# A change to a kernel

A Trainium2 kernel in raw Bass. Each change is traced through the code before it is run; then its result is given, and at the end why.

## The inputs

From the reference program:

~~~python
D_MODEL = 1024
BATCH = 1
SEQ = 1024
DEPTH = 1
GRID_W = 64
CTX_LEN = 256
CHUNK = 128
GMLP_HEADS = 4
GMLP_W = D_MODEL // 2
GMLP_DH = GMLP_W // GMLP_HEADS
MLSTM_HEADS = 4
MLSTM_W = D_MODEL // 2
MLSTM_DH = MLSTM_W // MLSTM_HEADS
D_MIX = GMLP_W + MLSTM_W
CONV_W = 3
N_EXPERTS = 16
EC_FACTOR = 2
D_EXPERT = 2 * D_MODEL
EPS = 1e-6
U_COL = 0
VG_COL = GMLP_W
Q_COL = 2 * GMLP_W
O_COL = Q_COL + MLSTM_W
K_COL = O_COL + MLSTM_W
PROJ_W = K_COL + 2 * MLSTM_W + 4 * MLSTM_HEADS
kernel_name = 'hybrid_gmlp_mlstm_expert_choice_dit_block'
_drawn_inputs = setup_inputs
def setup_inputs(seed: int = 0) -> dict:
    key = jax.random.key(seed)
    ks = jax.random.split(key, 22)
    nrm = lambda k, shape, s: jax.random.normal(k, shape, jnp.float32) * s
    f_bias = jnp.linspace(3.0, 6.0, MLSTM_HEADS, dtype=jnp.float32)
    return {
        'x': nrm(ks[0], (BATCH, SEQ, D_MODEL), 1.0),
        'c': nrm(ks[1], (BATCH, D_MODEL), 1.0),
        'ctx': nrm(ks[2], (BATCH, CTX_LEN, D_MODEL), 1.0),
        'c_ctx': nrm(ks[3], (D_MODEL,), 1.0),
        'w_mod': nrm(ks[4], (DEPTH, D_MODEL, 6 * D_MODEL), 0.5 * D_MODEL ** -0.5),
        'b_mod': nrm(ks[5], (DEPTH, 6 * D_MODEL), 0.02),
        'norm_mix_g': 1.0 + nrm(ks[6], (DEPTH, D_MODEL), 0.02),
        'w_in': nrm(ks[7], (DEPTH, D_MODEL, PROJ_W), D_MODEL ** -0.5),
        'conv_q': nrm(ks[8], (DEPTH, CONV_W, MLSTM_W), CONV_W ** -0.5),
        'conv_k': nrm(ks[9], (DEPTH, CONV_W, MLSTM_W), CONV_W ** -0.5),
        'b_igate': nrm(ks[10], (DEPTH, 2, MLSTM_HEADS), 0.1),
        'b_fgate': f_bias + nrm(ks[11], (DEPTH, 2, MLSTM_HEADS), 0.1),
        'gmlp_ws': nrm(ks[12], (DEPTH, GMLP_HEADS, CHUNK, CHUNK), CHUNK ** -0.5),
        'gmlp_bs': 1.0 + nrm(ks[13], (DEPTH, GMLP_HEADS, CHUNK), 0.02),
        'mlstm_norm_g': 1.0 + nrm(ks[14], (DEPTH, MLSTM_W), 0.02),
        'w_out': nrm(ks[15], (DEPTH, D_MIX, D_MODEL), D_MIX ** -0.5),
        'norm_ffn_g': 1.0 + nrm(ks[16], (DEPTH, D_MODEL), 0.02),
        'w_router': nrm(ks[17], (DEPTH, D_MODEL, N_EXPERTS), D_MODEL ** -0.5),
        'w_gate_e': nrm(ks[18], (DEPTH, N_EXPERTS, D_MODEL, D_EXPERT), D_MODEL ** -0.5),
        'w_up_e': nrm(ks[19], (DEPTH, N_EXPERTS, D_MODEL, D_EXPERT), D_MODEL ** -0.5),
        'w_down_e': nrm(ks[20], (DEPTH, N_EXPERTS, D_EXPERT, D_MODEL), D_EXPERT ** -0.5),
        'final_g': 1.0 + nrm(ks[21], (D_MODEL,), 0.02),
    }
def setup_inputs(seed=0):
    import zlib
    import numpy as np
    out = dict(_drawn_inputs(seed))
    spreads = {}
    factors = {'ctx': 16.374,
     'norm_mix_g': 7.75,
     'b_igate': 64.0,
     'gmlp_bs': 8.0,
     'mlstm_norm_g': 8.0,
     'norm_ffn_g': 8.0,
     'final_g': 7.372}
    for name, (base, spread) in spreads.items():
        noise = np.random.default_rng([zlib.crc32(name.encode()), seed]).standard_normal(out[name].shape)
        drawn = base * np.exp(spread * noise) if base else spread * noise
        out[name] = jnp.asarray(drawn.astype(out[name].dtype))
    for name, factor in factors.items():
        out[name] = (out[name] * factor).astype(out[name].dtype)
    return out
~~~

## The kernel

This version passes the check below. Parts that the changes do not touch are left out, as marked.

~~~python
import math
from contextlib import ExitStack
import concourse.bass as bass
from concourse import mybir
ALU = mybir.AluOpType
ACT = mybir.ActivationFunctionType
AX = mybir.AxisListType
F32 = mybir.dt.float32
F32R = mybir.dt.float32r
BF16 = mybir.dt.bfloat16
U32 = mybir.dt.uint32
P = 128
EPS = 1e-6
MASKED = -1e30
def hybrid_block(nc, x, c, ctx, c_ctx, w_mod, b_mod, norm_mix_g, w_in, conv_q, conv_k, b_igate, b_fgate,
                 gmlp_ws, gmlp_bs, mlstm_norm_g, w_out, norm_ffn_g, w_router, w_gate_e, w_up_e,
                 w_down_e, final_g, out, ffn_in, stream, modrows):
    D = x.shape[2]
    T = x.shape[1]
    TC = ctx.shape[1]
    KT = D // P
    NT = T // P
    NTC = TC // P
    NE = w_router.shape[2]
    CAP = 2 * T // NE
    H = gmlp_ws.shape[1]
    W = H * P
# ... lines 28 to 33 left out
    assert CAP == P and W == 512 and D == 1024 and H == 4
# ... lines 35 to 39 left out
    Q0, O0, K0 = 2 * W, 3 * W, 4 * W
    V0, G0 = K0 + W, K0 + 2 * W
    MODC = 6 * D // W
    MOD_A = 2 * D // W
    MOD_B = MODC - MOD_A
    MSLOT = 2
    MOD_ORDER = [0, 2, 1, 3]
    PIECES = [(("mod", i), n % 2) for n, i in enumerate(MOD_ORDER)]
# ... lines 48 to 54 stand in the diff
    ESLOT = 4
    GUC = DE // W
    DK = KT * W // D
    DC = DE // P // DK
    EC = 2 * GUC + DC
    assert EC % ESLOT == 0 and MOD_A == 4 and MOD_B == 8
    es = ExitStack()
    with es:
        def sb(st, name, shape, dt=F32):
            return st.enter_context(nc.sbuf_tensor(name, shape, dt))
        def sem(name):
            return es.enter_context(nc.semaphore(name))
        ring = sb(es, "ring", [P, MSLOT, KT, W])
        ident = sb(es, "ident", [P, P])
        ones = sb(es, "ones", [P, P])
        epsc = sb(es, "epsc", [P, 1])
        vcol = sb(es, "vcol", [P, P])
        scol = sb(es, "scol", [P, KT, 2])
        mod = sb(es, "mod", [P, 2 * KT, 2])
# ... lines 74 to 76 left out
        idx_f = sb(es, "idx_f", [P, NE])
        idx_u = sb(es, "idx_u", [P, NE], U32)
        gatec = sb(es, "gatec", [P, NE])
# ... lines 80 to 82 left out
        ymT = sb(mx, "ymT", [P, H, T])
        xs = ymT[:, :, :].rearrange("p h t -> p (h t)").rearrange("p (s d) -> p s d", s=4)
        macc = ymT[:, :, :].rearrange("p h t -> p (h t)").rearrange("p (i n) -> p i n", i=MOD_B)
        m2 = ExitStack()
        identb = sb(m2, "identb", [P, P], BF16)
        maskb = sb(m2, "maskb", [P, 2, H, P], BF16)
        zrow = sb(m2, "zrow", [ROWS, TC])
        rowU = sb(m2, "rowU", [ROWS, TA])
        rowF = sb(m2, "rowF", [ROWS, TA])
        rowB = sb(m2, "rowB", [ROWS, TA])
        rowM = sb(m2, "rowM", [ROWS, TA])
        mprev = sb(m2, "mprev", [ROWS, NB + 1])
        mprev_t = sb(m2, "mprev_t", [ROWS, NB])
        mend_t = sb(m2, "mend_t", [ROWS, NB])
        decay = sb(m2, "decay", [ROWS, NB])
        decb = sb(m2, "decb", [P, 2 * H, NB])
        colU = sb(m2, "colU", [P, NT, ROWS])
        colE = sb(m2, "colE", [P, NT, ROWS])
        colW = sb(m2, "colW", [P, NB + 1, ROWS])
        bns = sb(m2, "bns", [P, NT, H, 6])
        mv = sb(m2, "mv", [P, NT, H, 2])
        mvg = sb(m2, "mvg", [P, NT, 2])
        rsd = sb(m2, "rsd", [P, NT, H])
        floorc = sb(m2, "floorc", [ROWS, 1])
        kT = sb(m2, "kT", [P, H, T])
        kTc = sb(m2, "kTc", [P, H, TC])
        vt = sb(m2, "vt", [P, NTC + NT, H, V1])
# ... lines 110 to 127 stand in the diff
        st = sb(ml, "st", [P, 2, H, P])
        qs = sb(ml, "qs", [P, 2, H, P])
        vw = sb(ml, "vw", [P, 2, H, V1])
        den = sb(ml, "den", [P, 2, 3, H])
        ml.close()
        m2.close()
# ... lines 134 to 137 left out
        wr = sb(op, "wr", [P, KT, NE])
        xr = sb(op, "xr", [P, 2, D])
        x2 = sb(op, "x2", [P, 2, D])
        h2 = sb(op, "h2", [P, 2, D])
        h2T = sb(op, "h2T", [P, 2, KT, P])
# ... lines 143 to 148 stand in the diff
        topi = sb(op, "topi", [64, CAP], U32)
        topf = sb(op, "topf", [64, 2, CAP])
        topc = sb(op, "topc", [P, 2, 2, 32])
        topm = sb(op, "topm", [P, NE])
# ... lines 153 to 158 left out
        wh = sb(es, "wh", [P, 4, KT * W // 2], F32R)
        wl = sb(es, "wl", [P, 4, KT * W // 2], F32R)
        hidh = sb(es, "hidh", [P, DE // P, P], F32R)
        hidl = sb(es, "hidl", [P, DE // P, P], F32R)
        ring2 = sb(es, "ring2", [P, ESLOT - MSLOT, KT, W])
        sil = sb(es, "sil", [P, 2, W])
        hid = sb(es, "hid", [P, 2, W])
# ... lines 166 to 168 left out
        ps = es.enter_context(nc.psum_tensor("ps", [P, 8, 512], F32))
# ... lines 170 to 178 left out
        x_in = [sem(f"x_in{i}") for i in range(4)]
# ... lines 180 to 184 left out
        macc_in = sem("macc_in")
        macc_ready = sem("macc_ready")
        modb_done = sem("modb_done")
        modb_ready = sem("modb_ready")
        modrows_out = sem("modrows_out")
# ... lines 190 to 195 left out
        xt_ready = sem("xt_ready")
# ... lines 197 to 204 left out
        pj_done = sem("pj_done")
        pj_free = sem("pj_free")
# ... lines 207 to 211 left out
        q_ready = sem("q_ready")
# ... lines 213 to 224 left out
        s_free = sem("s_free")
# ... lines 226 to 254 left out
        x2_ready = sem("x2_ready")
        ss2_ready = sem("ss2_ready")
        h2_ready = sem("h2_ready")
        x2_out = [sem(f"x2_out{i}") for i in range(2)]
        h2_out = [sem(f"h2_out{i}") for i in range(2)]
# ... lines 260 to 265 stand in the diff
        aff_t = sem("aff_t")
        top_ready = sem("top_ready")
        top_t = sem("top_t")
        idx_ready = sem("idx_ready")
        fg_in = sem("fg_in")
        e_in = [sem(f"e_in{i}") for i in range(ESLOT)]
        hi_done = sem("hi_done")
        lo_done = sem("lo_done")
        mm_done = sem("mm_done")
# ... lines 275 to 293 left out
            def link(ins):
                n[0] += 1
                ins.then_inc(s, 1)
                eng.wait_ge(s, n[0])
# ... lines 298 to 300 left out
        whv = [wh[:, i, :] for i in range(4)]
        wlv = [wl[:, i, :] for i in range(4)]
        finv = ring2[:, :, :, :].rearrange("p s k n -> p (s k n)").rearrange("p (t d) -> p t d", t=NT)
        def eview(m):
            i = m // 2 % ESLOT
            v = (ring[:, i] if i < MSLOT else ring2[:, i - MSLOT]).rearrange("p k n -> p (k n)")
            n = KT * W // 2
            return v[:, m % 2 * n:(m % 2 + 1) * n]
        def landed_piece(eng, piece):
            eng.wait_ge(piece_in[SLOT[piece]], 16 * TURN[piece])
        mrow = kT[:, :, 0:W]
        VROW = {}
        at = 0
        for name, n in (("b_mod", 6 * KT), ("c", KT), ("c_ctx", KT), ("mix_g", KT),
                        ("conv_q", 3 * H), ("conv_k", 3 * H), ("mlstm_g", H)):
            VROW[name] = at
# ... lines 317 to 320 left out
        HALF = 512
        NH2 = T // HALF
        GROUPS = [("g", 0, 0)] + [("g", 1, h) for h in range(NH2)]
        for ct in range(H):
# ... lines 325 to 331 stand in the diff
                    "u": ("in", 0), "o": ("in", O0), "q": ("in", Q0)}
        def block_of(d, j):
            if j == 0:
                return 0, TC
            c0 = j - 1 if d == 0 else NT - j
            return TC + c0 * P, TC + (c0 + 1) * P
# ... lines 338 to 341 left out
        START = "t0 t1 t2 t3 r0 t4 t5 c0 r1 t6 t7 c1 r2 t8 t9 c2 r3 c3".split()
        STEPS = [(j, d) for j in range(NT) for d in range(2)]
        NS = len(STEPS)
# ... lines 345 to 348 left out
        ORDER = [chunk(s) for s in range(NT, NS)]
# ... lines 350 to 352 left out
        def _(pool):
            link = chain(pool, pool_step)
            for t in range(4):
                src = cf[t * P:(t + 1) * P, :] if t < NTC else xf[(t - NTC) * P:(t - NTC + 1) * P, :]
                pool.dma_start(xs[:, t, :], src).then_inc(x_in[t], 16)
            link(pool.memset(ident[:], 0.0))
            link(pool.affine_select(out=ident[:], in_=ident[:], compare_op=ALU.not_equal, fill=1.0, base=0,
# ... lines 360 to 362 left out
            pool.tensor_copy(identb[:], ident[:])
# ... lines 364 to 376 left out
            link(pool.memset(wg[:], 0.0))
# ... lines 378 to 382 left out
            for n in range(4):
                src = w_in[0][:, G0 + H * n:G0 + H * (n + 1)].rearrange("(k p) n -> p k n", p=P)
                pool.dma_start(wg[:, :, 32 * n:32 * n + H], src).then_inc(gates_in, 16)
                b = (b_igate, b_fgate)[n // 2][0, n % 2].rearrange("(h a) -> h a", a=1)
                pool.dma_start(gbias[32 * n:32 * n + H, :], b).then_inc(gates_in, 16)
            pool.dma_start(bsb[:], gmlp_bs[0].partition_broadcast(P)).then_inc(bs_in, 16)
# ... lines 389 to 403 stand in the diff
                    last = pool.affine_select(out=sel[:, H * d + h], in_=sel[:, H * d + h],
                                              compare_op=ALU.not_equal, fill=1.0, base=-(32 * d + h),
# ... lines 406 to 411 stand in the diff
                                (a2row, modrows[:, 2 * D:3 * D], s2_in), (sq, norm_ffn_g, s2_in),
                                (g2row, modrows[:, 3 * D:4 * D], g2_in)):
                pool.dma_start(dst[:], src[0].partition_broadcast(P)).then_inc(s, 16)
            for t in range(NT):
                if t >= 2:
                    pool.wait_ge(x2_ready, t - 1)
                pool.dma_start(xr[:, t % 2, :], xf[ORDER[t] * P:(ORDER[t] + 1) * P, :]).then_inc(xr_in[t % 2], 16)
            pool.wait_ge(g2_in, 16)
            pool.wait_ge(idx_ready, 1)
            pool.dma_start(fgrow[:], final_g.partition_broadcast(P)).then_inc(fg_in, 16)
            for i in range(2):
                pool.wait_ge(h2_out[i], 16 * (NT // 2))
                pool.wait_ge(x2_out[i], 16 * (NT // 2))
# ... lines 425 to 440 left out
            with pool.Fori(1, NE - 1) as e:
# ... lines 442 to 446 left out
            scatter(NE - 2)
            pool.wait_ge(added, 16 * (NE - 1))
            scatter(NE - 1)
            pool.wait_ge(added, 16 * NE)
# ... lines 451 to 457 stand in the diff
                        sp.wait_ge(moda_done, MOD_ORDER.index(i0) + 1)
                    elif k0 == "mod":
                        sp.wait_ge(macc_ready, i0 - MOD_A + 1)
                    else:
                        sp.wait_ge(pj_done, 1 + max(g for g, v in enumerate(GROUPS) if PIECE_OF.get(v[0]) == (k0, i0)))
                src = {"mod": lambda: wmod[:, :, c0 * W:(c0 + 1) * W], "in": lambda: win[:, :, c0:c0 + W],
                       "out": lambda: wout[:, :, c0 * W:(c0 + 1) * W]}[kind]()
                sp.dma_start(ring[:, slot], src).then_inc(piece_in[slot], 16)
                before[slot] = kind, c0
            def eslot(m):
                return ring[:, m] if m < MSLOT else ring2[:, m - MSLOT]
            def load(e, m):
                if m < 2 * GUC:
                    w, c0 = (w_gate_e, w_up_e)[m % 2], m // 2 * W
                    src = w[0][e, :, c0:c0 + W].rearrange("(k p) n -> p k n", p=P)
                    dst = eslot(m % ESLOT)
                else:
                    r0 = (m - 2 * GUC) * DK * P
                    src = w_down_e[0][e, r0:r0 + DK * P, :].rearrange("(k p) n -> p k n", p=P)
                    dst = eslot(m % ESLOT).rearrange("p k n -> p (k n)").rearrange("p (k n) -> p k n", k=DK)
                sp.dma_start(dst, src).then_inc(e_in[m % ESLOT], 16)
            for m in range(EC):
                if m < MSLOT:
                    sp.wait_ge(op_done, NT)
                elif m < ESLOT:
                    sp.wait_ge(ym_ready, NT)
                else:
                    sp.wait_ge(lo_done, 2 * (m - ESLOT + 1))
                load(0, m)
            with sp.Fori(1, NE) as e:
                for m in range(EC):
                    sp.wait_ge(lo_done, e * (2 * EC) + 2 * (m - ESLOT + 1))
                    load(e, m)
            sp.wait_ge(lo_done, 2 * EC * NE)
            sp.wait_ge(added, 16 * NE)
            for t in range(NT):
                sp.dma_start(finv[:, t, :], stream[t * P:(t + 1) * P, :]).then_inc(fin_in[t], 16)
            for t in range(NT):
                sp.wait_ge(fin_ready, t + 1)
                sp.dma_start(out[0][t * P:(t + 1) * P, :], finv[:, t, :]).then_inc(out_in, 16)
            sp.wait_ge(out_in, 16 * NT)
        @block.scalar
        def _(act):
# ... lines 501 to 504 left out
            for name, v in rows.items():
                n = v.shape[0] // P
                act.dma_start(vecs[VROW[name]:VROW[name] + n, :], v.rearrange("(r p) -> r p", p=P)).then_inc(vecs_in, 16)
# ... lines 508 to 513 left out
            def norm_copy(t):
                act.wait_ge(xt_ready, t + 1)
                dst = hcT[:, :, t * P:(t + 1) * P] if t < NTC else hT[:, :, (t - NTC) * P:(t - NTC + 1) * P]
                b = 2 * (t % 2)
                act.activation(dst, two(b, b + 2).rearrange("p (k t) -> p k t", k=KT), ACT.Copy).then_inc(xt_free, 1)
            for t in range(NTC + NT):
                act.wait_ge(x_in[t % 4], 16 * (t // 4 + 1))
# ... lines 521 to 523 left out
                act.activation(stat[:, 1, t:t + 1], stat[:, 0, t:t + 1], ACT.Sqrt, bias=epsc[:],
                               scale=1.0 / D).then_inc(ss_ready, 1)
# ... lines 526 to 528 left out
            act.wait_ge(xt_free, NTC + NT)
            for half in range(2):
                act.wait_ge(moda_ready, 2 * half + 2)
                for src, cond in ((hcT, 1), (hT, 0)):
                    for k in range(half * KT // 2 + 1, (half + 1) * KT // 2, 2):
                        act.activation(src[:, k], src[:, k], ACT.Identity, scale=amix[:, k, cond:cond + 1],
                                       bias=mod[:, k, cond:cond + 1]).then_inc(h_odd, 1)
            act.wait_ge(ws_t, 1)
            act.activation(wsT[:], ps[:, 6, :].rearrange("p (h q) -> p h q", h=H), ACT.Copy).then_inc(wsT_ready, 1)
            def take(g, dst, src, f=ACT.Copy):
                act.wait_ge(pj_done, g + 1)
                act.activation(dst, src, f).then_inc(pj_free, 1)
            act.wait_ge(gates_in, 8 * 16)
            for kind, blk, h in GROUPS[0:1 + NH2]:
                g = GAT[kind, blk, h]
                a, n = (0, TC) if blk == 0 else (TC + h * HALF, HALF)
                act.wait_ge(pj_done, g + 1)
                act.activation(rowU[:, a:a + n], ps[0:ROWS, g % 4, 0:n], ACT.Identity, bias=gbias[0:ROWS, :])
                act.activation(rowF[:, a:a + n], ps[64:64 + ROWS, g % 4, 0:n], ACT.Identity,
                               bias=gbias[64:64 + ROWS, :]).then_inc(pj_free, 1)
# ... lines 549 to 551 left out
            for ct in range(H):
                if ct >= 1:
                    act.wait_ge(convk_done, ct)
                g = GAT["kc", ct, 0]
                take(g, rawc[:, 1:1 + TC], ps[:, g % 4, 0:TC])
                for h in range(NH2):
                    g = GAT["k", ct, h]
                    take(g, raw[:, 1 + h * HALF:1 + (h + 1) * HALF], ps[:, g % 4, :])
                if ct >= 1:
                    act.activation(kTc[:, ct - 1], kTc[:, ct - 1], ACT.Silu)
                    act.activation(kT[:, ct - 1], kT[:, ct - 1], ACT.Silu).then_inc(k_ready, 1)
# ... lines 563 to 565 left out
            for n in range(NTC + NT):
                g = GAT[("vc", n, 0) if n < NTC else ("v", n - NTC, 0)]
# ... lines 568 to 571 left out
            act.activation(rowB[:, TC:TA], rowB[:, TC:TA], ACT.Exp, scale=-1.0, bias=floorc[:]).then_inc(rowe_ready, 1)
            act.wait_ge(roww_ready, 1)
            act.activation(rowU[:], rowU[:], ACT.Exp).then_inc(rowe_ready, 1)
            for n in range(NT):
                g = GAT["vg", n, 0]
                take(g, vg[:, n, :], ps[:, g % 4, :], ACT.Gelu_apprx_tanh)
            for ct in range(H):
                for h in range(NH2):
                    g = GAT["u", ct, h]
                    take(g, ygT[:, ct, h * HALF:(h + 1) * HALF], ps[:, g % 4, :], ACT.Gelu_apprx_tanh)
# ... lines 582 to 596 stand in the diff
                    act.wait_ge(convq_done, ct)
                for h in range(NH2):
                    g = GAT["q", ct, h]
                    take(g, raw[:, 1 + h * HALF:1 + (h + 1) * HALF], ps[:, g % 4, :])
                if ct >= 1:
# ... lines 602 to 607 stand in the diff
            act.wait_ge(colU_ready, 1)
            for s in range(NS + 4):
                if s < NS:
                    d, c0 = STEPS[s][1], chunk(s)
# ... lines 612 to 614 left out
                    for h in range(H):
                        last = act.activation(et[:, s % 2, h], ps[:, 2, h * P:(h + 1) * P], ACT.Exp,
                                              bias=colU[:, c0, 32 * d + h:32 * d + h + 1])
                    last.then_inc(e_done, 1)
                    if s < NSU:
# ... lines 620 to 623 left out
                        act.activation(kt[:, s % 2], ps[:, 0, :].rearrange("p (h d) -> p h d", h=H),
                                       ACT.Copy).then_inc(kt_c, 1)
# ... lines 626 to 632 left out
                if NT <= s - 3 < NS:
# ... lines 634 to 636 left out
                    for h in range(H):
                        last = act.activation(hs[:, c1, h], hs[:, c1, h], ACT.Identity, scale=rsd[:, c1, h:h + 1],
# ... lines 639 to 644 left out
                    act.activation(rsd[:, c1], mv[:, c1, :, 1], ACT.Sqrt, bias=epsc[:]).then_inc(hroot_ready, 1)
            def feature_copy(t):
                act.wait_ge(h2_t, t + 1)
                if t >= 2:
# ... lines 649 to 654 stand in the diff
                if t >= 1:
                    act.wait_ge(ss2_ready, t)
                else:
                    act.wait_ge(a2_ready, 1)
                link(act.activation(sq[:], x2[:, t % 2, :], ACT.Square, accum_out=stat[:, 0, t:t + 1]))
                act.activation(stat[:, 1, t:t + 1], stat[:, 0, t:t + 1], ACT.Sqrt, bias=epsc[:],
                               scale=1.0 / D).then_inc(ss2_ready, 1)
                if t >= 1:
# ... lines 663 to 687 stand in the diff
                        if not first or q >= 2:
                            act.wait_ge(hid_done, e * GUC + q - 1)
                        act.activation(sil[:, q % 2], ps[:, 2 * (q % 2), :], ACT.Silu).then_inc(sil_done, 1)
                    if m % 4 == 1 and 9 <= m < 4 * GUC + 6:
                        q = (m - 9) // 4
                        act.wait_ge(hid_t, e * GUC + q + 1)
                        act.activation(hidh[:, 4 * q:4 * q + 4], ps[:, 4, :].rearrange("p (k t) -> p k t", k=4),
# ... lines 695 to 700 stand in the diff
            with act.Fori(1, NE - 1) as e:
                expert(e, False, False)
            expert(NE - 1, False, True)
            for t in range(NT):
# ... lines 705 to 707 left out
                else:
                    act.wait_ge(hid_done, NE * GUC)
                link(act.activation(sil[:].rearrange("p a n -> p (a n)"), finv[:, t, :], ACT.Square,
                                    accum_out=stat[:, 0, t:t + 1]))
                act.activation(stat[:, 1, t:t + 1], stat[:, 0, t:t + 1], ACT.Sqrt, bias=epsc[:],
                               scale=1.0 / D).then_inc(froot_ready, 1)
        @block.tensor
        def _(pe):
            def mm(o, l, r, start, stop):
                return pe.matmul(o, l, r, start=start, stop=stop)
            pe.wait_ge(consts_in, 1)
            pe.wait_ge(vecs_in, 16 * 7)
            pe.transpose(ps[:, 4, 0:NVEC], vecs[0:NVEC, :], ident[0:NVEC, 0:NVEC]).then_inc(vec_t, 1)
            def token_tile(t):
# ... lines 722 to 724 left out
                for k in range(KT):
                    last = pe.transpose(ps[:, 2 * (t % 2) + k // 4, k % 4 * P:(k % 4 + 1) * P],
                                        xs[:, t % 4, k * P:(k + 1) * P], ident[:])
                last.then_inc(xt_ready, 1)
            def mod_rows(n):
                piece = "mod", MOD_ORDER[n]
# ... lines 731 to 754 left out
            pe.wait_ge(xt_free, NTC + NT)
# ... lines 756 to 758 left out
            def group(g):
                kind, i, h = GROUPS[g]
                if g >= 4:
                    pe.wait_ge(pj_free, g - 3)
                o = ps[:, g % 4, :]
                if kind == "g":
                    src, a, n = (hcT, 0, TC) if i == 0 else (hT, h * HALF, HALF)
                    for k in range(KT):
                        features_ready(k, min(i, 1))
                        last = mm(o[:, 0:n], wg[:, k, :], src[:, k, a:a + n], k == 0, k == KT - 1)
                    last.then_inc(pj_done, 1)
                    return
                piece = PIECE_OF[kind]
                w = ring[:, SLOT[piece]]
                first = GROUPS[g - 1][0] == "g" or PIECE_OF[GROUPS[g - 1][0]] != PIECE_OF[kind]
                if first:
                    landed_piece(pe, piece)
                for k in range(KT):
                    if kind in ("vc", "v", "vg"):
                        src = hcT if kind == "vc" else hT
                        last = mm(o, src[:, k, i * P:(i + 1) * P], w[:, k, :], k == 0, k == KT - 1)
                    elif kind == "kc":
                        last = mm(o[:, 0:TC], w[:, k, i * P:(i + 1) * P], hcT[:, k, :], k == 0, k == KT - 1)
                    else:
                        last = mm(o, w[:, k, i * P:(i + 1) * P], hT[:, k, h * HALF:(h + 1) * HALF],
                                  k == 0, k == KT - 1)
                last.then_inc(pj_done, 1)
            for g in range(GAT["vg", 0, 0]):
                group(g)
            pe.wait_ge(rowU_ready, 1)
            for n in range(NT):
                last = pe.transpose(ps[:, 4, n * ROWS:(n + 1) * ROWS], rowU[:, TC + n * P:TC + (n + 1) * P],
                                    ident[0:ROWS, 0:ROWS])
            last.then_inc(colU_t, 1)
            for g in range(GAT["vg", 0, 0], GAT["q", 0, 0]):
                group(g)
                i = g - GAT["u", 0, 0]
                if 0 <= i < MOD_B:
                    pe.wait_ge(macc_ready, i + 1)
                    if i >= 3:
                        pe.wait_ge(modb_ready, i - 2)
                    mm(ps[0:1, 5 + i % 3, :], ones[:, 0:1], macc[:, i, :], True, True).then_inc(modb_done, 1)
            pe.wait_ge(vln_ready, 1)
            pe.wait_ge(modb_ready, MOD_B)
            pe.wait_ge(wsT_ready, 1)
            for n in range(NT):
                if n >= 2:
                    pe.wait_ge(s_free, n - 1)
                for h in range(H):
                    last = mm(ps[:, 6 + n % 2, h * P:(h + 1) * P], vg[:, n, h * P:(h + 1) * P], wsT[:, h], True, True)
# ... lines 809 to 811 left out
            for n in range(NT):
                pe.transpose(ps[:, 4, n * ROWS:(n + 1) * ROWS], rowB[:, TC + n * P:TC + (n + 1) * P],
                             ident[0:ROWS, 0:ROWS])
            for n in range(NTC + NT):
# ... lines 816 to 828 stand in the diff
            for n in range(NTC):
                for h in range(H):
                    last = pe.transpose(ps[:, 2 * n, h * P:(h + 1) * P], kTc[:, h, n * P:(n + 1) * P], ident[:])
                last.then_inc(ckt_t, 1)
            pe.wait_ge(ckt_c, NTC)
            for d in range(2):
                pe.wait_ge(cvw_done, d + 1)
                for h in range(H):
                    o = ps[:, CTXBANKS[d][h // 2], h % 2 * V1:(h % 2 + 1) * V1]
                    for n in range(NTC):
                        last = mm(o, kt[:, n, h], vw[:, n, h], n == 0, n == NTC - 1)
                last.then_inc(cst_done, 1)
            def front(s):
                d, c0 = STEPS[s][1], chunk(s)
                a, b = c0 * P, (c0 + 1) * P
                if s >= 1:
                    pe.wait_ge(e_done, s)
                mm(ps[:, 2, :], identb[:], maskb[:, d].rearrange("p h t -> p (h t)"), True, False)
                for h in range(H):
                    last = mm(ps[:, 2, h * P:(h + 1) * P], sel[0:ROWS, H * d + h], rowM[:, TC + a:TC + b],
# ... lines 849 to 853 left out
                for h in range(H):
                    mm(ps[:, 3, h * P:(h + 1) * P], sel[0:ROWS, H * d + h], rowF[:, TC + a:TC + b], True, True)
                for h in range(H):
                    last = mm(ps[:, 1, h * P:(h + 1) * P], kT[:, h, a:b], qT[:, h, a:b], True, True)
# ... lines 858 to 866 left out
            def back(s):
                d, c0 = STEPS[s][1], chunk(s)
# ... lines 869 to 889 left out
            pe.wait_ge(q_ready, H)
# ... lines 891 to 893 left out
            for s in range(NS + 3):
# ... lines 895 to 898 left out
                if NT <= s - 3:
# ... lines 900 to 903 left out
                    for h in range(H):
                        last = pe.transpose(ps[:, 7, h * P:(h + 1) * P], hs[:, chunk(s - 3), h], ident[:])
                    last.then_inc(hn_t, 1)
            def y_tile(k, t):
                src = ygT if k < H else ymT
# ... lines 909 to 911 left out
            def out_projection(t):
# ... lines 913 to 918 left out
                for n in range(2):
                    for k in range(KT):
                        last = mm(ps[:, 2 * (t % 2) + n, :], y_tile(k, ORDER[t]), ring[:, SLOT["out", n], k, :],
                                  k == 0, k == KT - 1)
                last.then_inc(op_done, 1)
            def to_features(t):
# ... lines 925 to 927 left out
                for k in range(KT):
                    last = pe.transpose(ps[:, 4 + k // 4, k % 4 * P:(k % 4 + 1) * P],
                                        h2[:, t % 2, k * P:(k + 1) * P], ident[:])
                last.then_inc(h2_t, 1)
            def route(t):
                pe.wait_ge(h2_c, t + 1)
# ... lines 934 to 941 stand in the diff
                    out_projection(t)
# ... lines 943 to 948 stand in the diff
            last.then_inc(aff_t, 1)
            pe.wait_ge(top_ready, 1)
            for i in range(2):
                last = pe.transpose(ps[:, 2, 64 * i:64 * (i + 1)], topf[:, i], ident[0:64, 0:64])
            last.then_inc(top_t, 1)
            def mm3(o, lh, ll, rh, rl, start, stop):
                mm(o, ll, rh, start, False)
                mm(o, lh, rl, False, False)
                return mm(o, lh, rh, False, stop)
            def features(e, r):
                pe.wait_ge(xe_in, e * 16 + 16)
                if isinstance(e, int) and e == 0 and r == 0:
                    pe.wait_ge(idx_ready, 1)
# ... lines 962 to 964 left out
                for k in range(hk):
                    last = pe.transpose(ps[:, 7, k * P:(k + 1) * P], xe[:, (r * hk + k) * P:(r * hk + k + 1) * P],
                                        ident[:])
                last.then_inc(xe_t, 1)
            def expert(e, first, last_one):
                pe.wait_ge(xel_done, 2 * e + 2)
                for m in range(2 * EC):
                    pe.wait_ge(lo_done, e * (2 * EC) + m + 1)
                    pm, hf = m // 2, m % 2
                    if pm < 2 * GUC:
                        q = pm // 2
                        if pm % 2 == 0 and hf == 0 and (not first or q >= 2):
                            pe.wait_ge(hid_done, e * GUC + q - 1)
                        o = ps[:, 2 * (q % 2) + pm % 2, :]
                        for kk in range(KT // 2):
                            k = hf * (KT // 2) + kk
                            last = mm3(o, xeh[:, k], xel[:, k], whv[m % 4][:, kk * W:(kk + 1) * W],
                                       wlv[m % 4][:, kk * W:(kk + 1) * W], k == 0, k == KT - 1)
                    else:
                        if m == 4 * GUC and not first:
# ... lines 985 to 994 left out
                    last.then_inc(mm_done, 1)
# ... lines 996 to 1012 left out
        def _(dve):
            link = chain(dve, dve_step)
            dve.wait_ge(vec_t, 1)
            dve.tensor_copy(vcol[:, 0:NVEC], ps[:, 4, 0:NVEC]).then_inc(vcol_ready, 1)
# ... lines 1017 to 1045 left out
            dve.wait_ge(xt_free, NTC + NT)
# ... lines 1047 to 1060 left out
            dve.wait_ge(pj_free, 1 + NH2)
# ... lines 1062 to 1108 left out
            for ct in range(H):
                dve.wait_ge(pj_free, GAT["k", ct, NH2 - 1] + 1)
                link(conv(kTc[:, ct], rawc, TC, VROW["conv_k"], ct))
                conv(kT[:, ct], raw, T, VROW["conv_k"], ct).then_inc(convk_done, 1)
            dve.wait_ge(macc_in, 16)
# ... lines 1114 to 1118 left out
            dve.tensor_tensor(lat(rowU), lat(rowU), per_block(mend_t), ALU.subtract).then_inc(roww_ready, 1)
            for n in range(NT):
# ... lines 1121 to 1123 left out
                dve.wait_ge(pj_free, GAT["vg", n, 0] + 1)
# ... lines 1125 to 1135 left out
            for i in range(MOD_B):
                dve.wait_ge(modb_done, i + 1)
                last = dve.tensor_copy(macc[0:1, i, :], ps[0:1, 5 + i % 3, :]).then_inc(modb_ready, 1)
            dve.wait_ge(bs_in, 16)
            dve.wait_ge(pj_free, GAT["u", H - 1, NH2 - 1] + 1)
            for n in range(NT):
# ... lines 1142 to 1145 left out
                dve.tensor_tensor(yv, yv, tmp, ALU.mult).then_inc(s_free, 1)
# ... lines 1147 to 1150 left out
            for ct in range(H):
                dve.wait_ge(pj_free, GAT["q", ct, NH2 - 1] + 1)
                conv(qT[:, ct], raw, T, VROW["conv_q"], ct).then_inc(convq_done, 1)
# ... lines 1154 to 1174 left out
            def close_step(s):
                d, c0 = STEPS[s][1], chunk(s)
# ... lines 1177 to 1208 left out
            for s in range(NS + 4):
                if s < NS:
                    d, c0 = STEPS[s][1], chunk(s)
                    if s < NSU:
                        if s >= 2:
                            dve.wait_ge(su_done, s - 1)
                        weigh(vw[:, s % 2], NTC + c0, d).then_inc(vw_done, 1)
# ... lines 1216 to 1235 left out
                if NT <= s - 4 < NS:
                    n, c1 = s - 4 - NT, chunk(s - 4)
                    dve.wait_ge(hn_t, n + 1)
                    yv = ymT[:, :, c1 * P:(c1 + 1) * P]
                    dve.tensor_tensor(yv, yv, ps[:, 7, :].rearrange("p (h t) -> p h t", h=H),
                                      ALU.mult).then_inc(ym_ready, 1)
            def normed(t):
                dve.wait_ge(ss2_ready, t + 1)
                link(dve.reciprocal(stat[:, 2, t:t + 1], stat[:, 1, t:t + 1]))
                if t >= 2:
                    dve.wait_ge(h2_out[t % 2], 16 * (t // 2))
# ... lines 1247 to 1255 left out
            for t in range(NT):
                dve.wait_ge(op_done, t + 1)
                if t >= 2:
                    dve.wait_ge(x2_out[t % 2], 16 * (t // 2))
                dve.tensor_tensor(x2[:, t % 2], two(2 * (t % 2), 2 * (t % 2) + 2), grow[:], ALU.mult).then_inc(op_free, 1)
                dve.wait_ge(xr_in[t % 2], 16 * (t // 2 + 1))
                dve.wait_ge(op_free, t + 1)
                dve.tensor_tensor(x2[:, t % 2], x2[:, t % 2], xr[:, t % 2], ALU.add).then_inc(x2_ready, 1)
# ... lines 1264 to 1271 stand in the diff
                              ALU.subtract).then_inc(ex_arg, 1)
            dve.wait_ge(ex_done, 1)
            link(dve.tensor_reduce(srt[:, 1, :], eaff[:], AX.X, ALU.add))
            link(dve.reciprocal(srt[:, 1, :], srt[:, 1, :]))
            for q in range(2):
                n = slice(q * NT // 2, (q + 1) * NT // 2)
                last = dve.tensor_tensor(aff[:, :, q, 0:NE], eaff[:, n],
                                         srt[:, 1, n].unsqueeze(2).to_broadcast([P, NT // 2, NE]), ALU.mult)
# ... lines 1280 to 1297 left out
            ia, ib, va, vb = (topc[:, i, q, 0:NE] for i in range(2) for q in range(2))
            dve.tensor_tensor(gatec[:], va, vb, ALU.max)
            dve.tensor_tensor(topm[:], va, vb, ALU.is_ge)
            link(dve.tensor_tensor(idx_f[:], ia, ib, ALU.subtract))
            link(dve.tensor_tensor(idx_f[:], idx_f[:], topm[:], ALU.mult))
            link(dve.tensor_tensor(idx_u[:], idx_f[:], ib, ALU.add))
            dve.nop().then_inc(idx_ready, 1)
            def gather_index(e):
                dve.tensor_copy(idx_e[:, 0:1], idx_u[:, bass.ds(e, 1)]).then_inc(idxg_ready, 1)
            def features_low(e, r):
                hk = KT // 2
                dve.wait_ge(xeh_done, 2 * e + r + 1)
                dve.tensor_tensor(xel[:, r * hk:(r + 1) * hk], ps[:, 7, :].rearrange("p (k t) -> p k t", k=hk),
                                  xeh[:, r * hk:(r + 1) * hk].bitcast(F32), ALU.subtract).then_inc(xel_done, 1)
            def weighted(e, loop):
# ... lines 1313 to 1315 left out
                link2(dve.tensor_copy(gate_e[:, 0:1], gatec[:, bass.ds(e, 1)]), e)
                dve.wait_ge(mm_done, e * (2 * EC) + 2 * EC)
                dve.scalar_tensor_tensor(out=yw[:], in0=two(5, 7), scalar=gate_e[:, 0:1], in1=g2row[:],
                                         op0=ALU.mult, op1=ALU.mult).then_inc(yw_done, 1)
# ... lines 1320 to 1329 stand in the diff
                        dve.wait_ge(xe_in, e * 16 + 16)
                        gather_index(e + 1)
                    if m % 4 == 3 and 7 <= m < 4 * GUC + 4:
                        q = (m - 7) // 4
                        dve.wait_ge(sil_done, e * GUC + q + 1)
                        if not first or q >= 2:
# ... lines 1336 to 1338 left out
                    if m % 4 == 1 and 9 <= m < 4 * GUC + 6:
                        q = (m - 9) // 4
                        dve.wait_ge(hidh_done, e * GUC + q + 1)
                        dve.tensor_tensor(hidl[:, 4 * q:4 * q + 4], ps[:, 4, :].rearrange("p (k t) -> p k t", k=4),
                                          hidh[:, 4 * q:4 * q + 4].bitcast(F32), ALU.subtract).then_inc(hidl_done, 1)
                    if not last_one and m in (21, 23):
# ... lines 1345 to 1350 stand in the diff
            expert(1, False, False, True)
            with dve.Fori(2, NE - 1) as e:
                expert(e, False, False)
            expert(NE - 1, False, True)
            weighted(NE - 1, True)
# ... lines 1356 to 1361 left out
_INS = ['x', 'c', 'ctx', 'c_ctx', 'w_mod', 'b_mod', 'norm_mix_g', 'w_in', 'conv_q', 'conv_k', 'b_igate', 'b_fgate',
        'gmlp_ws', 'gmlp_bs', 'mlstm_norm_g', 'w_out', 'norm_ffn_g', 'w_router', 'w_gate_e', 'w_up_e', 'w_down_e',
        'final_g']
def kernel(**inputs):
# ... lines 1366 to 1370 left out
    for name in _INS:
        a = np.ascontiguousarray(inputs[name])
        arrays[f"in_{name}"] = a
        args.append(nc.dram_tensor(f"in_{name}", a.shape, mybir.dt.from_np(a.dtype), kind="ExternalInput").ap())
    shape = inputs["x"].shape
    out = nc.dram_tensor("out_0", shape, F32, kind="ExternalOutput").ap()
    ffn_in = nc.dram_tensor("ffn_in", shape[1:], F32, kind="Internal").ap()
    stream = nc.dram_tensor("stream", shape[1:], F32, kind="Internal").ap()
    modrows = nc.dram_tensor("modrows", (1, 4 * shape[2]), F32, kind="Internal").ap()
    hybrid_block(nc, *args, out, ffn_in, stream, modrows)
    r = run_bass_kernel_spmd(nc, [arrays], core_ids=[0])
    return r.results[0]["out_0"]
~~~

## The check

Each version is built for the chip and then run in the instruction-level simulator with its race detector on. The run must end, and the outputs must be finite and agree with the reference within bounds. A version can fail by a data race, a semaphore race, a deadlock, NaN or inf, wrong values, a read of memory that it has not written, or a refusal by the build. The simulator fills memory that was never written with NaN and refuses most reads of bytes that still belong to an earlier tile.

## Change 1, to the kernel above

~~~diff
--- before.py
+++ after.py
@@ -48,7 +48,7 @@
     PIECES += [(("in", K0), 0), (("in", V0), 1)]
     PIECES += [(("mod", MOD_A + i), 0) for i in range(4)] + [(("in", W), 0)]
     PIECES += [(("mod", MOD_A + i), 1) for i in (4, 5)] + [(("in", 0), 1)]
-    PIECES += [(("mod", MOD_A + i), 0) for i in (6, 7)] + [(("in", O0), 0), (("in", Q0), 1)]
+    PIECES += [(("mod", MOD_A + i), 0) for i in (6, 7)] + [(("in", Q0), 0), (("in", O0), 1)]
     PIECES += [(("out", 0), 0), (("out", 1), 1)]
     SLOT = dict(PIECES)
     TURN = {p: sum(s == q for _, q in PIECES[:n + 1]) for n, (p, s) in enumerate(PIECES)}
@@ -110,18 +110,18 @@
         qv = sb(m2, "qv", [P, H * T])
         qT = qv[:, :].rearrange("p (h t) -> p h t", h=H)
         vg = qv[:, :].rearrange("p (n w) -> p n w", n=NT)
+        wg = sb(m2, "wg", [P, KT, P])
+        sel = wg[:, 0:2 * H]
         pj = ExitStack()
         hT = sb(pj, "hT", [P, KT, T])
         raw = sb(pj, "raw", [P, T + 2])
         rawc = sb(pj, "rawc", [P, TC + 2])
-        wg = sb(pj, "wg", [P, KT, P])
         gbias = sb(pj, "gbias", [P, 1])
         wsT = sb(pj, "wsT", [P, H, P])
         bsb = sb(pj, "bsb", [P, H, P])
         pj.close()
         ml = ExitStack()
         hs = sb(ml, "hs", [P, NT, H, P])
-        sel = sb(ml, "sel", [P, 2 * H, P])
         state = sb(ml, "state", [P, 2, H, V1])
         kt = sb(ml, "kt", [P, 2, H, P])
         et = sb(ml, "et", [P, 2, H, P])
@@ -143,6 +143,7 @@
         sq = sb(op, "sq", [P, D])
         aff = sb(op, "aff", [P, NT // 2, 2, 32])
         eaff = sb(op, "eaff", [P, NT, NE])
+        lgT = sb(op, "lgT", [NE, NT, P])
         srt = sb(op, "srt", [P, 2, NT])
         affT = sb(op, "affT", [64, T // 2])
         topv = sb(op, "topv", [64, CAP])
@@ -260,6 +261,8 @@
         h2_t = sem("h2_t")
         h2_c = sem("h2_c")
         rt_done = sem("rt_done")
+        lg_c = sem("lg_c")
+        lg_t = sem("lg_t")
         ex_arg = sem("ex_arg")
         ex_done = sem("ex_done")
         aff_ready = sem("aff_ready")
@@ -325,7 +328,7 @@
             GROUPS += [("kc", ct, 0)] + [("k", ct, h) for h in range(NH2)]
         GROUPS += [("vc", n, 0) for n in range(NTC)] + [("v", n, 0) for n in range(NT)]
         GROUPS += [("vg", n, 0) for n in range(NT)]
-        for kind in "uoq":
+        for kind in "uqo":
             GROUPS += [(kind, ct, h) for ct in range(H) for h in range(NH2)]
         GAT = {g: n for n, g in enumerate(GROUPS)}
         PIECE_OF = {"kc": ("in", K0), "k": ("in", K0), "vc": ("in", V0), "v": ("in", V0), "vg": ("in", W),
@@ -389,15 +392,7 @@
             for t in range(4, NTC + NT):
                 pool.wait_ge(xt_ready, t - 3)
                 pool.dma_start(xs[:, t % 4, :], xf[(t - NTC) * P:(t - NTC + 1) * P, :]).then_inc(x_in[t % 4], 16)
-            pool.wait_ge(xt_ready, NTC + NT)
-            link(pool.memset(macc[:], 0.0))
-            pool.dma_start(macc[0:1].rearrange("p i n -> p (i n)"),
-                           b_mod[0:1, MOD_A * W:MODC * W]).then_inc(macc_in, 16)
-            pool.wait_ge(modb_ready, MOD_B)
-            pool.dma_start(modrows, macc[0:1].rearrange("p i n -> p (i n)")).then_inc(modrows_out, 16)
-            pool.wait_ge(pj_done, len(GROUPS))
-            pool.wait_ge(q_ready, H)
-            pool.wait_ge(s_free, NT)
+            pool.wait_ge(pj_done, 1 + NH2)
             link(pool.memset(sel[:], 0.0))
             for d in range(2):
                 for h in range(H):
@@ -406,6 +401,12 @@
                                               pattern=[[0, P]], channel_multiplier=1)
             link(last)
             pool.sem_inc(sel_ready, 1)
+            pool.wait_ge(xt_ready, NTC + NT)
+            link(pool.memset(macc[:], 0.0))
+            pool.dma_start(macc[0:1].rearrange("p i n -> p (i n)"),
+                           b_mod[0:1, MOD_A * W:MODC * W]).then_inc(macc_in, 16)
+            pool.wait_ge(modb_ready, MOD_B)
+            pool.dma_start(modrows, macc[0:1].rearrange("p i n -> p (i n)")).then_inc(modrows_out, 16)
             pool.wait_ge(ym_ready, NT)
             pool.dma_start(wr[:], w_router[0].rearrange("(k p) n -> p k n", p=P)).then_inc(wr_in, 16)
             for dst, src, s in ((grow, modrows[:, 0:D], g_in), (b2row, modrows[:, D:2 * D], s2_in),
@@ -451,7 +452,9 @@
         @block.sync
         def _(sp):
             before = {}
-            for (kind, c0), slot in PIECES:
+            for n, ((kind, c0), slot) in enumerate(PIECES):
+                if n < 2:
+                    sp.wait_ge(x_in[2 * n + 1], 16)
                 if slot in before:
                     k0, i0 = before[slot]
                     if k0 == "mod" and i0 < MOD_A:
@@ -582,15 +585,6 @@
                 if ct == 0:
                     act.wait_ge(vgstat_ready, 1)
                     act.activation(rsd[:, :, 0], mvg[:, :, 1], ACT.Sqrt, bias=epsc[:]).then_inc(vgroot_ready, 1)
-            act.wait_ge(modrows_out, 16)
-            for ct in range(H):
-                for h in range(NH2):
-                    g = GAT["o", ct, h]
-                    act.wait_ge(pj_done, g + 1)
-                    half_o = ymT[:, ct, h * HALF:(h + 1) * HALF]
-                    link(act.activation(half_o, ps[:, g % 4, :], ACT.Sigmoid))
-                    act.activation(half_o, half_o, ACT.Copy,
-                                   scale=vcol[:, VROW["mlstm_g"] + ct:VROW["mlstm_g"] + ct + 1]).then_inc(pj_free, 1)
             act.wait_ge(s_free, NT)
             for ct in range(H):
                 if ct >= 1:
@@ -602,6 +596,15 @@
                     act.activation(qT[:, ct - 1], qT[:, ct - 1], ACT.Silu).then_inc(q_ready, 1)
             act.wait_ge(convq_done, H)
             act.activation(qT[:, H - 1], qT[:, H - 1], ACT.Silu).then_inc(q_ready, 1)
+            act.wait_ge(modrows_out, 16)
+            for ct in range(H):
+                for h in range(NH2):
+                    g = GAT["o", ct, h]
+                    act.wait_ge(pj_done, g + 1)
+                    half_o = ymT[:, ct, h * HALF:(h + 1) * HALF]
+                    link(act.activation(half_o, ps[:, g % 4, :], ACT.Sigmoid))
+                    act.activation(half_o, half_o, ACT.Copy,
+                                   scale=vcol[:, VROW["mlstm_g"] + ct:VROW["mlstm_g"] + ct + 1]).then_inc(pj_free, 1)
             for n in range(NTC):
                 act.wait_ge(ckt_t, n + 1)
                 act.activation(kt[:, n], ps[:, 2 * n, :].rearrange("p (h d) -> p h d", h=H), ACT.Copy).then_inc(ckt_c, 1)
@@ -649,6 +652,9 @@
                     act.wait_ge(rt_done, t - 1)
                 act.activation(h2T[:, t % 2], two(4, 6).rearrange("p (k t) -> p k t", k=KT),
                                ACT.Copy).then_inc(h2_c, 1)
+            def logit_copy(t):
+                act.wait_ge(rt_done, t + 1)
+                act.activation(lgT[:, ORDER[t], :], ps[0:NE, 7, 0:P], ACT.Copy).then_inc(lg_c, 1)
             for t in range(NT):
                 act.wait_ge(x2_ready, t + 1)
                 act.dma_start(stream[ORDER[t] * P:(ORDER[t] + 1) * P, :], x2[:, t % 2, :]).then_inc(x2_out[t % 2], 16)
@@ -663,25 +669,31 @@
                     act.wait_ge(h2_ready, t)
                     act.dma_start(ffn_in[ORDER[t - 1] * P:(ORDER[t - 1] + 1) * P, :], h2[:, (t - 1) % 2, :]).then_inc(h2_out[(t - 1) % 2], 16)
                     feature_copy(t - 1)
+                if t >= 2:
+                    logit_copy(t - 2)
             act.wait_ge(h2_ready, NT)
             act.dma_start(ffn_in[ORDER[NT - 1] * P:(ORDER[NT - 1] + 1) * P, :], h2[:, (NT - 1) % 2, :]).then_inc(h2_out[(NT - 1) % 2], 16)
+            logit_copy(NT - 2)
             feature_copy(NT - 1)
+            logit_copy(NT - 1)
             act.wait_ge(ex_arg, 1)
             act.activation(eaff[:], eaff[:], ACT.Exp).then_inc(ex_done, 1)
-            act.wait_ge(idx_ready, 1)
             def features_high(e, r):
                 act.wait_ge(xe_t, 2 * e + r + 1)
                 hk = KT // 2
                 act.activation(xeh[:, r * hk:(r + 1) * hk], ps[:, 7, :].rearrange("p (k t) -> p k t", k=hk),
                                ACT.Copy).then_inc(xeh_done, 1)
+            def split_high(e, m, first):
+                if m % 2 == 0:
+                    pm = m // 2
+                    act.wait_ge(e_in[pm % ESLOT], e * (16 * EC // ESLOT) + 16 * (pm // ESLOT + 1))
+                if not first or m >= 4:
+                    act.wait_ge(mm_done, e * (2 * EC) + m - 3)
+                act.activation(whv[m % 4], eview(m), ACT.Copy).then_inc(hi_done, 1)
             def expert(e, first, last):
                 for m in range(2 * EC):
-                    if m % 2 == 0:
-                        pm = m // 2
-                        act.wait_ge(e_in[pm % ESLOT], e * (16 * EC // ESLOT) + 16 * (pm // ESLOT + 1))
                     if not first or m >= 4:
-                        act.wait_ge(mm_done, e * (2 * EC) + m - 3)
-                    act.activation(whv[m % 4], eview(m), ACT.Copy).then_inc(hi_done, 1)
+                        split_high(e, m, first)
                     if m % 4 == 3 and 7 <= m < 4 * GUC + 4:
                         q = (m - 7) // 4
                         act.wait_ge(mm_done, e * (2 * EC) + 4 * q + 4)
@@ -695,6 +707,9 @@
                                        ACT.Copy).then_inc(hidh_done, 1)
                     if not last and m in (21, 23):
                         features_high(e + 1, (m - 21) // 2)
+            for m in range(4):
+                split_high(0, m, True)
+            act.wait_ge(idx_ready, 1)
             features_high(0, 0)
             features_high(0, 1)
             expert(0, True, False)
@@ -816,13 +831,15 @@
                 last = pe.transpose(ps[:, 5, n * ROWS:(n + 1) * ROWS], rowU[:, n * P:(n + 1) * P],
                                     ident[0:ROWS, 0:ROWS])
             last.then_inc(cols_t, 1)
-            for g in range(GAT["q", 0, 0], len(GROUPS)):
+            for g in range(GAT["q", 0, 0], GAT["o", 0, 0]):
                 group(g)
             pe.wait_ge(sel_ready, 1)
             pe.wait_ge(s_free, NT)
             for r in range(2 * H):
                 last = mm(ps[:, 7, r * NB:(r + 1) * NB], sel[0:ROWS, r], decay[:], True, True)
             last.then_inc(cols_t, 1)
+            for g in range(GAT["o", 0, 0], len(GROUPS)):
+                group(g)
             pe.wait_ge(k_ready, H)
             pe.wait_ge(cols_ready, 1)
             pe.wait_ge(pj_free, len(GROUPS))
@@ -934,8 +951,10 @@
                 if t == 0:
                     pe.wait_ge(wr_in, 16)
                     pe.wait_ge(ym_ready, NT)
+                if t >= 1:
+                    pe.wait_ge(lg_c, t)
                 for k in range(KT):
-                    last = mm(ps[:, 7, ORDER[t] * NE:(ORDER[t] + 1) * NE], h2T[:, t % 2, k], wr[:, k, :], k == 0, k == KT - 1)
+                    last = mm(ps[0:NE, 7, 0:P], wr[:, k, :], h2T[:, t % 2, k], k == 0, k == KT - 1)
                 last.then_inc(rt_done, 1)
             for t in range(NT + 2):
                 if t < NT:
@@ -943,6 +962,10 @@
                 if t >= 2:
                     to_features(t - 2)
                     route(t - 2)
+            pe.wait_ge(lg_c, NT)
+            for n in range(NT):
+                last = pe.transpose(ps[:, 6, n * NE:(n + 1) * NE], lgT[:, n, :], ident[0:NE, 0:NE])
+            last.then_inc(lg_t, 1)
             pe.wait_ge(aff_ready, 1)
             for n in range(NT // 2):
                 last = pe.transpose(ps[0:64, 0, n * P:(n + 1) * P], aff[:, n].rearrange("p a e -> p (a e)"), ident[:])
@@ -1264,8 +1287,8 @@
                 if t >= 1:
                     normed(t - 1)
             normed(NT - 1)
-            dve.wait_ge(rt_done, NT)
-            lg = ps[:, 7, 0:NT * NE].rearrange("p (n e) -> p n e", n=NT)
+            dve.wait_ge(lg_t, 1)
+            lg = ps[:, 6, 0:NT * NE].rearrange("p (n e) -> p n e", n=NT)
             link(dve.memset(aff[:], 0.0))
             link(dve.tensor_reduce(srt[:, 0, :], lg, AX.X, ALU.max))
             dve.tensor_tensor(eaff[:], lg, srt[:, 0, :].unsqueeze(2).to_broadcast([P, NT, NE]),
@@ -1320,10 +1343,13 @@
             def link2(ins, e):
                 ins.then_inc(gate_ready, 1)
                 dve.wait_ge(gate_ready, e + 1)
+            def split_low(e, m):
+                dve.wait_ge(hi_done, e * (2 * EC) + m + 1)
+                dve.tensor_tensor(wlv[m % 4], eview(m), whv[m % 4].bitcast(F32), ALU.subtract).then_inc(lo_done, 1)
             def expert(e, first, last_one, second=False):
                 for m in range(2 * EC):
-                    dve.wait_ge(hi_done, e * (2 * EC) + m + 1)
-                    dve.tensor_tensor(wlv[m % 4], eview(m), whv[m % 4].bitcast(F32), ALU.subtract).then_inc(lo_done, 1)
+                    if not first or m >= 2:
+                        split_low(e, m)
                     if m == 3 and not first:
                         weighted(e - 1, not second)
                     if m == 5 and not last_one:
@@ -1345,6 +1371,8 @@
                         features_low(e + 1, (m - 21) // 2)
             dve.wait_ge(idx_ready, 1)
             dve.tensor_copy(idx_e[:, 0:1], idx_u[:, 0:1]).then_inc(idxg_ready, 1)
+            for m in range(2):
+                split_low(0, m)
             features_low(0, 0)
             features_low(0, 1)
             expert(0, True, False)
~~~

### Trace

1. The hunks, in order.
 - PIECES: Q0 goes to ring slot 0 and O0 to slot 1.
 - SBUF: `wg` moves from `pj` to `m2`; `sel` becomes a view of `wg`, 8 x 128 fp32.
 - `lgT` [16, 8, 128], 4096 B, is added in `op`. New semaphores `lg_c`, `lg_t`.
 - GROUPS: order u, q, o.
 - Pool: `sel` is built before the `macc` block, behind `pj_done` 3; three waits removed.
 - SP: waits on `x_in[1]` and `x_in[3]` before the first two pieces.
 - ACT: the o block follows q; `logit_copy`; the first four `split_high` run before `idx_ready`.
 - PE: the sel matmuls sit between q and o; router operands are swapped; eight transposes go into bank 6.
 - DVE: logits from bank 6; two `split_low` run before `features_low`.

2. Slots. Slot 0 holds mod 11 before Q0, so SP waits `macc_ready` 8. Slot 1 holds ("in", 0) before O0, so SP waits the last u group's `pj_done`. ("out", 0) then follows Q0 and waits the last q group; ("out", 1) waits the last o group. SLOT and TURN are derived from the list. The groups consume in the same order, so this closes.

3. `sel` over `wg`. Does any gate matmul still read `wg` at the memset? Groups 0, 1, 2 are the only readers and increment `pj_done` to 3; Pool waits `1 + NH2` = 3. Matmul increments fire at completion, in order. Those groups need modulation A, the token tiles and Pool's earlier gate loads (`gates_in`), none of which needs `macc_in`, so the earlier wait makes no cycle. `macc` still waits `xt_ready` 10. Space: `m2` grows 4096 B while `pj` and `ml` each lose 4096 B, so both peaks stand.

4. Order q, then sel matmuls, then o. PE waits `sel_ready` and `s_free` 8 before writing bank 7. The gMLP products in banks 6 and 7 have been read by then; the writes of `decay` are in left-out lines. Groups use only banks g%4, that is 0 to 3, so DVE reading bank 7 meets no o group there. ACT takes u, q, o in the PE order, hence `pj_free, g - 3` counts correctly. The o block keeps `modrows_out` before writing `ymT`. The context phase still waits `pj_free, len(GROUPS)`. No cycle appears.

5. SP waits. `x_in[1]` reaches 16 only through the DMA of t=1; t=5 is issued after `xt_ready` 2. The wait cannot be filled by a mixture. Same for `x_in[3]`.

6. Router shapes. `wr[:, k, :]` is [128, 16] stationary, `h2T[:, t % 2, k]` is [128, 128] moving, giving [16, 128] in bank 7, one fp32 accumulation group. Route 0 has no `lg_c` wait; route 1 waits `lg_c` 1. ACT iteration 2 runs `feature_copy(1)` then `logit_copy(0)`. `feature_copy(1)` needs `to_features(1)`, at PE trip 3, behind route(0) at trip 2, which needs no logit copy. Middle: route(3) needs `lg_c` 3, from `logit_copy(2)` at ACT trip 4, before `feature_copy(4)`. Last: `logit_copy(6)`, `feature_copy(7)`, `logit_copy(7)`; route(7) needs `lg_c` 7 and `h2_c` 8, both available. No deadlock. The transposes read `lgT[:, n, :]` [16, 128] and give [128, 16] in bank 6, columns 16n; `ORDER[t]` indexes `lgT`. The eight columns fill 128 elements, and DVE waits `lg_t`. Values agree.

7. Early splits: counts. `split_high` for m=0..3 raises `hi_done` to 4, and the first expert starts at m=4; `split_low` 0, 1 waits `hi_done` 1, 2 and the expert goes on at m=2. `e_in[0]` and `e_in[1]` come from SP after `op_done` 8. Nothing is doubled or skipped.

8. Early splits: memory. Who else owns the bytes of `wh` and `wl` when they are first written? In the former order ACT's first `whv` write and DVE's first `wlv` write followed `features_high` or `features_low`. Those hang on `xe_in`, which Pool raises after `pool.wait_ge(h2_out[i], ...)` and `pool.wait_ge(x2_out[i], ...)` (gather lines left out). Now ACT's writes follow only `ex_done`, and DVE's first two follow only `idx_ready`.

9. Do those bytes overlap `op`? The closing lines between `topm` and `wh` are left out. Sizes decide what they must be: `wh` 32 KiB, `wl` 32, `hidh` and `hidl` 16, `ring2` 32, `sil` and `hid` 8, making 120 KiB. `ring` 32 and `ygT` plus `ymT` 32 come below, and the printed `op` tensors take about 47 KiB. Without overlay this exceeds the 208 KiB that the Trainium skill's SBUF page gives as usable. So the late buffers reuse the bytes of `op`.

10. Where does `x2` fall? `ring2` is loaded after `op_done` 8 and `ym_ready` 8, while `op` buffers are alive, so `op` must end at or below R, the start of `ring2`. Allocation order puts `wl` at R-49152 to R-16384, and `wl[0:2]` at R-49152 to R-32768. After `x2` come `h2` 8192, `h2T` 8192, `sq` 4096 and a tail of 10368 bytes with `lgT`: 30848. Any unseen tensor after these only pushes `x2` lower. So `x2` spans at most R-39040 to R-30848. Placed there it overlaps `wl[1]`; placed lower it overlaps `wl[0]` or `wh`, which runs from R-81920. It would have to end below R-81920 to escape, and that needs some 50 KiB before `wh` that the printed buffers do not supply.

11. Is the last `x2` store ordered with that write? Stores are `act.dma_start(stream[...], x2[:, t % 2, :]).then_inc(x2_out[t % 2], 16)`. DVE waits `x2_out[t % 2], 16 * (t // 2)`: at t=7 that is 48, covering t=1, 3, 5. The stores of t=6 and t=7 raise the counts to 64, and only Pool's printed lines wait for `16 * (NT // 2)`. ACT issued those stores, but issuing is not completion; the Trainium skill's DMA page gives only the completion semaphore as an order. `idx_ready` descends from `h2_ready`, `lg_t` and `ex_done`, none of which waits for a store's end. The same holds for the final `h2` stores.

12. Does the +4096 of `lgT` push `op` into `ring2`? The total depends on left-out lines; it could be another overlap and is not relied on.

13. Weighing: the counts, banks and slots hold, with no deadlock. The exposed access is DVE's `split_low(0, m)`, or ACT's early `split_high`, writing over `x2` while the store of t=6 or 7 may still read it, with nothing between them. The exact addresses rest on left-out lines, so doubt remains. The forecast is a data race reported in SBUF; a pass remains if the layout keeps `x2` clear.

Verdict before the run: it fails with a data race (chance of passing: 36 in 100).

### Result

The version failed with a data race.

~~~text
RaceCondition: Single-core race (core 0)
WRITE(wl) without proper synchronization with prior op READ(x2) that updates x2_out1 to 64, but this WRITE only waited on x2_out1 >= 48. The prior op is SDMA packets on HWDGE queue of Activation (qActDynamicHW) engines 0,1,2,3,4,5,6,7,8,9,10,11,12,13,14,15 (#21 on engine 0).
Prior Instruction I-1001 : ACT DMACopy wait:S[x2_ready]>=8 out=[dt.float32@stream_set:[[1024, 128], [1, 1024]]] in=[dt.float32@x2_set+1024:[[2048, 128], [1, 1024]]] queue=qActDynamicHW mode=Copy oob_is_err=True cce_op=AluOpType.bypass single_packet=False ant_dge_precooked=True  update:S[x2_out1]+=16
Current Instruction I-5603 : DVE TensorTensor wait:S[hi_done]>=2 out=[dt.float32r@wl_set+2048:[[8192, 128], [1, 2048]]] in=[dt.float32@ring_set+2048:[[8192, 128], [1, 2048]], dt.float32@wh_set+2048:[[8192, 128], [1, 2048]]] op=AluOpType.subtract  update:S[lo_done]++1
~~~

## Trying a fix

Step 11 found it: `split_low(0, 1)`, I-5603, has only `x2_out1` 48, while the t=7 store, I-1001, reads `x2[1]` until 64. Let DVE wait for both stores' final counts before `wl`; waiting there leaves the index copy and ACT's splits early. `h2_out` stops at 48 likewise.

~~~diff
--- before.py
+++ after.py
@@ -1372,4 +1372,7 @@
             dve.wait_ge(idx_ready, 1)
             dve.tensor_copy(idx_e[:, 0:1], idx_u[:, 0:1]).then_inc(idxg_ready, 1)
+            for i in range(2):
+                dve.wait_ge(x2_out[i], 16 * (NT // 2))
+                dve.wait_ge(h2_out[i], 16 * (NT // 2))
             for m in range(2):
                 split_low(0, m)
~~~

Counts of 64 prove all `x2` and `h2` stores have finished reading before `wl` is written. The stores depend on nothing after this wait, so no cycle arises. As `x2[1]` meets `wl[1]`, both halves likely lie above `wh`, so ACT's early writes miss them. The remaining risk is a hidden overlap with left-out tensors, or the larger `op` tail meeting `ring2`; the run got past those loads, so a pass is likely. Chance of passing: 84 in 100.

The patched version passed the check.

The pass confirms that DVE's waits at 64 order the reported write after the store. The `x2_out[0]` and `h2_out` waits were not tested alone. It cures the fault in the simulator (not run on a chip), and gives up only overlap of the two early `split_low` with the last stores. "the run got past those loads" is not shown: `split_low(0, 1)` needs only piece 0, whose second half it reads from `ring`, and no piece in `ring2`.

## Why change 1 failed

The deciding rule is in the Trainium skill's DMA page: only the full completion count shows that a DMA is done, so its having been issued does not order another engine's write after its reads. In the passing kernel every `split_low` came after `features_low`, which hangs on `xe_in`, likely raised only after Pool's waits for the full counts; the gather lines are left out.

On a chip nothing holds the write back either: a late store could send `wl` values into `stream`. How often that would happen is not run.

The trace in hindsight. Steps 10 and 11 decided it. Step 8 is too narrow twice. "follow only `ex_done`": `split_high` also waits `e_in[0]` or `e_in[1]`. "follow only `idx_ready`": `split_low` also waits `hi_done` 1 and 2. None of these waits for the last stores to end, so the finding stands. Step 11's "none of which waits for a store's end" is likewise true only of the last stores: `h2_ready` comes after DVE's waits of up to 48 on `x2_out` and `h2_out`. Steps 4, 8, 9 and 10 lean on left-out lines; the message settles the overlap of `x2` with `wl`. Step 13's second suspect, ACT's early `split_high` over `x2`, is not guarded by the patch, yet the patched version passes, so `wh` likely does not meet those stores. Step 12's doubt is likewise not borne out by the simulator.

To carry over. When a write is moved ahead of a wait, list which other orders that wait carried, and check every earlier owner of the reused bytes. Compare the DMA completion count that the writing engine has seen with the full count of the last stores.
